# A change to a kernel

A Trainium2 kernel in raw Bass. Each change is traced through the code before it is run; then its result is given, and at the end why.

## The inputs

From the reference program:

~~~python
D_MODEL = 1024
BATCH = 1
SEQ = 256
DEPTH = 1
GRID_W = 64
CTX_LEN = 256
MIX_W = D_MODEL
POOL_W = MIX_W // 2
SSM_W = MIX_W - POOL_W
POOL_WINDOWS = (2, 4, 8, 16)
POOL_GROUPS = len(POOL_WINDOWS)
POOL_GW = POOL_W // POOL_GROUPS
SSM_GROUP = 16
SSM_GROUPS = SSM_W // SSM_GROUP
SSM_STATE = 64
N_EXPERTS = 32
N_EXPERT_GROUPS = 4
EXPERTS_PER_GROUP = N_EXPERTS // N_EXPERT_GROUPS
TOP_K = 2
D_EXPERT = D_MODEL // 2
ROUTE_BLOCK = 128
EPS = 1e-6
DT_MIN = 0.001
DT_MAX = 0.1
N_MOD = 6
kernel_name = "hybrid_pool_s5_moe_prefix_dit"
_drawn_inputs = setup_inputs
def setup_inputs(seed: int = 0) -> dict:
    key = jax.random.key(seed)
    ks = jax.random.split(key, 32)
    nrm = lambda k, shape, s: jax.random.normal(k, shape, jnp.float32) * s
    D = D_MODEL
    G, P, I = SSM_GROUPS, SSM_STATE, SSM_GROUP
    a_im_init = jnp.broadcast_to(math.pi * jnp.arange(P, dtype=jnp.float32), (DEPTH, 2, G, P))
    return {
        "x": nrm(ks[0], (BATCH, SEQ, D), 1.0),
        "c": nrm(ks[1], (BATCH, D), 1.0),
        "ctx": nrm(ks[2], (BATCH, CTX_LEN, D), 1.0),
        "c_ctx": nrm(ks[3], (D,), 1.0),
        "w_mod": nrm(ks[4], (DEPTH, D, N_MOD * D), 0.5 * D ** -0.5),
        "b_mod": nrm(ks[5], (DEPTH, N_MOD * D), 0.02),
        "g_mix": 1.0 + nrm(ks[6], (DEPTH, D), 0.02),
        "g_ffn": 1.0 + nrm(ks[7], (DEPTH, D), 0.02),
        "w_in": nrm(ks[8], (DEPTH, D, MIX_W), D ** -0.5),
        "w_out": nrm(ks[9], (DEPTH, MIX_W, D), MIX_W ** -0.5),
        "w_pool": nrm(ks[10], (DEPTH, POOL_GROUPS, POOL_GW, POOL_GW), POOL_GW ** -0.5),
        "s_pool": 1.0 + nrm(ks[11], (DEPTH, POOL_W), 0.02),
        "ssm_a_re": -0.5 + nrm(ks[12], (DEPTH, 2, G, P), 0.01),
        "ssm_a_im": a_im_init + nrm(ks[13], (DEPTH, 2, G, P), 0.01),
        "ssm_log_dt": jax.random.uniform(ks[14], (DEPTH, 2, G), jnp.float32, math.log(DT_MIN), math.log(DT_MAX)),
        "ssm_b_re": nrm(ks[15], (DEPTH, 2, G, P, I), (2 * I) ** -0.5),
        "ssm_b_im": nrm(ks[16], (DEPTH, 2, G, P, I), (2 * I) ** -0.5),
        "ssm_c_re": nrm(ks[17], (DEPTH, 2, G, I, P), (2 * P) ** -0.5),
        "ssm_c_im": nrm(ks[18], (DEPTH, 2, G, I, P), (2 * P) ** -0.5),
        "ssm_d": nrm(ks[19], (DEPTH, SSM_W), 1.0),
        "w_glu": nrm(ks[20], (DEPTH, SSM_W, SSM_W), SSM_W ** -0.5),
        "b_glu": nrm(ks[21], (DEPTH, SSM_W), 0.02),
        "w_router": nrm(ks[22], (D, N_EXPERTS), D ** -0.5),
        "b_router": nrm(ks[23], (N_EXPERTS,), 0.01),
        "w_gate": nrm(ks[24], (DEPTH, N_EXPERTS, D, D_EXPERT), D ** -0.5),
        "w_up": nrm(ks[25], (DEPTH, N_EXPERTS, D, D_EXPERT), D ** -0.5),
        "w_down": nrm(ks[26], (DEPTH, N_EXPERTS, D_EXPERT, D), D_EXPERT ** -0.5),
        "g_final": 1.0 + nrm(ks[27], (D,), 0.02),
    }
def setup_inputs(seed=0):
    import zlib
    import numpy as np
    out = dict(_drawn_inputs(seed))
    spreads = {}
    factors = {'ctx': 47.864,
     'c_ctx': 29.344,
     'g_mix': 3.061,
     's_pool': 3.651,
     'ssm_a_re': 62.56,
     'ssm_a_im': 19.977,
     'ssm_log_dt': 27.597,
     'ssm_b_re': 24.272,
     'ssm_b_im': 29.68,
     'ssm_c_re': 58.885,
     'ssm_c_im': 23.416,
     'b_glu': 46.817,
     'g_final': 9.646,
     'g_ffn': 4.044}
    for name, (base, spread) in spreads.items():
        noise = np.random.default_rng([zlib.crc32(name.encode()), seed]).standard_normal(out[name].shape)
        drawn = base * np.exp(spread * noise) if base else spread * noise
        out[name] = __import__('jax').numpy.asarray(drawn.astype(out[name].dtype))
    for name, factor in factors.items():
        out[name] = (out[name] * factor).astype(out[name].dtype)
    return out
~~~

## The kernel

This version passes the check below. Parts that the changes do not touch are left out, as marked.

~~~python
from contextlib import ExitStack
import numpy as np
import concourse.bass as bass
from concourse import mybir
ALU = mybir.AluOpType
ACT = mybir.ActivationFunctionType
AX = mybir.AxisListType
F32 = mybir.dt.float32
I32 = mybir.dt.int32
P = 128
GRID = 64
WINDOWS = (2, 4, 8, 16)
L = 8
SG = 16
SLOTS = 64
BIG = 65536.0
HUGE = 1e30
EPS = 1e-6
MAGIC = 12582912.0
TWO_PI = 6.283185307179586
PI_A = 6.28125
PI_B = float(np.float32(int((TWO_PI - PI_A) * 2 ** 21) / 2 ** 21))
PI_C = float(np.float32(TWO_PI - PI_A - PI_B))
C_ID, C_UP, C_ONE, C_IOTA, C_STACK, C_COLS = 0, 128, 256, 384, 512, 544
V_C, V_CC, V_GM, V_GF, V_SP, V_D, V_BG, V_A = 0, 8, 16, 24, 32, 36, 40, 44
V_COLS = V_A + 3 * 32
def shape_constants():
    k = np.zeros((P, C_COLS), np.float32)
    k[:, C_ID:C_ID + P] = np.eye(P)
    k[:, C_UP:C_UP + P] = np.triu(np.ones((P, P)), 1)
    k[:, C_ONE:C_ONE + P] = 1.0
    k[:, C_IOTA:C_IOTA + 2 * SLOTS] = np.arange(2 * SLOTS) % SLOTS
    k[:, C_STACK:C_STACK + 32] = np.tile(np.eye(32), (4, 1))
    return k
def pooling_matrices():
    t = np.arange(P)
    m = np.zeros((P, len(WINDOWS), P), np.float32)
    for g, w in enumerate(WINDOWS):
        row, at = t // GRID, t % GRID
        lo, hi = np.maximum(at - w // 2, 0), np.minimum(at + w // 2, GRID)
        inside = (row[:, None] == row[None, :]) & (at[:, None] >= lo[None, :]) & (at[:, None] < hi[None, :])
        m[:, g] = inside / (hi - lo)[None, :].astype(np.float32) - np.eye(P)
    return m.reshape(P, -1)
def hybrid_block(nc, x, ctx, w_mod, columns, ssm_bc, b_mod_rows, w_in, w_out, w_pool, w_glu, w_router, b_router,
                 w_gate, w_up, w_down, g_final, consts, pool_consts, out):
    D = x.shape[2]
    KD = D // P
    T = x.shape[1]
    NT = T // P
    NE = w_router.shape[1]
    NGRP = 4
    EPG = NE // NGRP
    F = w_gate.shape[3]
    FC = F // P
    NC = T // L
    DG = 32
    GP = 16
    with ExitStack() as stack:
        def sb(name, floats, dt=F32):
            return stack.enter_context(nc.sbuf_tensor(name, [P, floats], dt))
        sems = {}
        def S(name):
            if name not in sems:
                sems[name] = stack.enter_context(nc.semaphore(name))
            return sems[name]
# ... lines 66 to 68 left out
        cb = sb("cb", 4096)
# ... lines 70 to 73 left out
        vt = sb("vt", V_COLS)
# ... lines 75 to 83 left out
        ps = stack.enter_context(nc.psum_tensor("ps", [P, 8, 512], F32))
        ident = cst[:, C_ID:C_ID + P]
        upper = cst[:, C_UP:C_UP + P]
        ones = cst[:, C_ONE:C_ONE + P]
        iota = cst[:, C_IOTA:C_IOTA + 2 * SLOTS]
        stack4 = cst[:, C_STACK:C_STACK + NE]
        wm = [wts[:, 0:2048], wts[:, 2048:4096], r2[:, :]]
        ST = wts[:, 4096:12288].rearrange("p (d r g m) -> p d r g m", d=2, r=2, g=GP)
        WB = wts[:, 12288:12288 + 8192].rearrange("p (k n) -> p k n", k=KD)
        TT = ra[:, 4096:8192].rearrange("p (t n) -> p t n", t=L)
        E = wts[:, 4096:4608]
# ... lines 95 to 104 left out
        SS = wts[:, 20480:24576]
        HP = ra[:, 2048:4096].rearrange("p (r g c) -> p r g c", r=2, g=DG)
        SA = rc[:, :].rearrange("p (d r g s j) -> p d r g s j", d=2, r=2, g=GP, s=L)
        MO = rc[:, :].rearrange("p (d r g n) -> p d r g n", d=2, r=2, g=GP)
        Br = cb[:, 0:1024].rearrange("p (d r g j) -> p d r g j", d=2, r=2, g=GP)
        CT = cb[:, 1024:2048].rearrange("p (d r g j) -> p d r g j", d=2, r=2, g=GP)
        BC = cb[:, 0:2048]
        pmat = cb[:, 0:512].rearrange("p (g t) -> p g t", g=4)
        uP = cb[:, 2048:3072].rearrange("p (t n) -> p t n", t=NT)
        pT = cb[:, 3072:4096].rearrange("p (g t) -> p g t", g=4)
        tmpv = ut[:, 1024:2048].rearrange("p (n w) -> p n w", w=32)
        UTs = ut[:, :].rearrange("p (s q h c) -> p s q h c", s=L, q=4, h=2)
        KS = wts[:, 20480:21504].rearrange("p (d q s j) -> p d q s j", d=2, q=4, s=L)
        KT = ra[:, 2048:3072].rearrange("p (d n) -> p d n", d=2)
        modrow = mr[:, :].rearrange("p (r n) -> p r n", r=3)
        LP = lam[:, :].rearrange("p (k r g) -> p k r g", k=9, r=2)
        PW = pws[:, :].rearrange("p (d r g s) -> p d r g s", d=2, r=2, g=GP)
        silc = sil[:, :].rearrange("p (k m) -> p k m", k=KD)
        MC = mcol[:, :].rearrange("p (v k q) -> p v k q", v=6, k=KD)
        wrt = ut[:, 1024:1024 + KD * NE].rearrange("p (k e) -> p k e", k=KD)
        ysb = rc[:, 0:1024]
        ysum = rc[:, 1024:2048].rearrange("p (q t c) -> p q t c", q=4, t=L)
        G = rc[:, 2048:3072].rearrange("p (q t c) -> p q t c", q=4, t=L)
        sg = rc[:, 3072:4096].rearrange("p (q t c) -> p q t c", q=4, t=L)
        g1b = cb[:, 3072:4096]
        g2b = rc[:, 5120:6144]
        gfb = r2[:, 0:1024]
        x2 = rc[:, 6144:8192].rearrange("p (t d) -> p t d", t=NT)
        xn2 = ra[:, 0:2048].rearrange("p (t d) -> p t d", t=NT)
        h2T = ra[:, 2048:4096].rearrange("p (k t) -> p k t", k=KD)
# ... lines 135 to 138 left out
        PT = cb[:, 0:256]
        oS = cb[:, 256:1280]
        Pm = cb[:, 1280:1536].rearrange("p (t b s) -> p t b s", t=NT, b=2)
        PG = cb[:, 1536:1792].rearrange("p (t b s) -> p t b s", t=NT, b=2)
        rt = cb[:, 2048:4096]
        NCOL = 4 * NE + 4
        posx = ut[:, 0:NT * NCOL].rearrange("p (t e) -> p t e", t=NT)
        wx = ut[:, 512:512 + NT * NCOL].rearrange("p (t e) -> p t e", t=NT)
        A1 = aux[:, 0:16].rearrange("p (k q) -> p k q", q=2)
        A2, sh2 = aux[:, 16:24], aux[:, 24:32]
# ... lines 149 to 153 left out
        def tv(n):
            return vt[:, V_A + 32 * n:V_A + 32 * n + 32] if n <= T_LDT else tmpv[:, n, :]
# ... lines 156 to 172 left out
        u_dram = nc.dram_tensor("u_scratch", [P, 2048], F32).ap()
        block = stack.enter_context(nc.Block())
        def gu_load(eng, b, e, half, which="gate up"):
            k = slice(4 * half, 4 * half + 4)
            for name, dst, src in (("gate", Wg, w_gate), ("up", Wu, w_up)):
                if name in which:
                    eng.dma_start(dst[b][:, k, :],
                                  src[0, e].rearrange("(k p) f -> p k f", p=P)[:, k, :]).then_inc(S(f"gu_in{b}{half}"), 16)
        def down_load(eng, pair):
            for h in range(2):
                for b in range(2):
                    eng.dma_start(Wd[b][:, :, 512 * h:512 * h + 512],
                                  w_down[0, pair(b), :, 512 * h:512 * h + 512].rearrange("(k p) d -> p k d", p=P)).then_inc(S(f"down_in{h}"), 16)
        @block.sync
        def _(sp):
            sp.dma_start(vt[:, :], columns).then_inc(S("vec_in"), 16)
            sp.dma_start(modrow[0:97:32], b_mod_rows.rearrange("j (r n) -> j r n", r=3)).then_inc(S("bmod_in"), 16)
            sp.dma_start(cst[:, :], consts).then_inc(S("cst_in"), 16)
            def mod_chunk(r, k):
                n = r * KD + k
                if n >= 3:
                    sp.wait_ge(S("mod_used"), n - 2)
                sp.dma_start(wm[n % 3], w_mod[0, k * P:(k + 1) * P, 2048 * r:2048 * (r + 1)]).then_inc(S(f"wmod_in{n % 3}"), 16)
            w_in_v = w_in[0].rearrange("(k p) n -> p k n", p=P)
            mod_chunk(0, 0)
            sp.dma_start(BC, ssm_bc).then_inc(S("bc_in"), 16)
            mod_chunk(0, 1)
            mod_chunk(0, 2)
            xv = [ctx[0, 0:P], ctx[0, P:2 * P], x[0, 0:P], x[0, P:2 * P]]
            for t in range(4):
                sp.dma_start(xc[:, t, :], xv[t]).then_inc(S(f"x_in{t}"), 16)
            for k in range(3, KD):
                mod_chunk(0, k)
            sp.dma_start(WB[:, :, 512:1024], w_in_v[:, :, 512:1024]).then_inc(S("win_ssm_in"), 16)
            sp.dma_start(WB[:, :, 0:512], w_in_v[:, :, 0:512]).then_inc(S("win_pool_in"), 16)
            for k in range(5):
                mod_chunk(1, k)
            sp.wait_ge(S("u_out"), 16 * 4)
            for s in range(L):
# ... lines 212 to 227 left out
            for k in range(3):
                mod_chunk(2, k)
            sp.wait_ge(S("mix_pool"), 1)
            sp.wait_ge(S("hp_ready"), 1)
            gu_load(sp, 0, 0, 0, "up")
            gu_load(sp, 0, 0, 1, "up")
            down_load(sp, lambda b: b)
            sp.wait_ge(S("y_mm"), 1)
            for t in range(NT):
                sp.dma_start(x2[:, t, :], x[0, t * P:(t + 1) * P]).then_inc(S(f"xres_in{t}"), 16)
            for k in range(3, KD):
                mod_chunk(2, k)
            sp.wait_ge(S("mod_used"), 3 * KD)
            gu_load(sp, 0, 0, 0, "gate")
            gu_load(sp, 0, 0, 1, "gate")
            sp.wait_ge(S("mix_mm"), 4)
            gu_load(sp, 1, 1, 0)
            gu_load(sp, 1, 1, 1)
            sp.wait_ge(S("passes_ready"), 1)
            last_pair = sp.value_load(pairs[0:1, 0:1], min_val=NE // 2 - 1, max_val=2 * NE - 1)
            with sp.Fori(0, last_pair) as i:
                for b in range(2):
# ... lines 250 to 262 left out
        def _(gp):
            gp.memset(cb[:, 2048:4096], 0.0).then_inc(S("cb_zero"), 1)
            gp.wait_ge(S("mhalf_set"), 1)
            for t in range(4):
                gp.wait_ge(S("ss_ready"), t + 1)
                gp.tensor_scalar(ms[:, t:t + 1], ms[:, t:t + 1], 1.0 / D, EPS, ALU.mult, ALU.add).then_inc(S("ms_ready"), 1)
                gp.wait_ge(S("ms_ready"), t + 1)
                gp.tensor_tensor(rstd[:, t:t + 1], ms[:, t:t + 1], mhalf, ALU.pow).then_inc(S("rstd_ready"), 1)
            gp.wait_ge(S("bc_in"), 16)
            gp.wait_ge(S("cb_zero"), 1)
            for a in range(2):
                for r in range(2):
                    for d in range(2):
                        gp.tensor_scalar(CBv[64 * a:64 * a + 64, d, r, :, 16 * a:16 * a + 16], CT[64 * a:64 * a + 64, d, r],
                                         1.0 if r == 0 else -1.0, None, ALU.mult).then_inc(S("cb_part"), 1)
                        gp.wait_ge(S("cb_part"), 4 * a + 2 * r + d + 1)
            gp.sem_inc(S("cb_ready"), 1)
            gp.wait_ge(S("mod_col"), 1)
            gv = vt[:, V_GM:V_GM + 8].unsqueeze(2).broadcast_to([P, KD, 2])
            gp.tensor_tensor(A1, MC[:, 1, :, :], gv, ALU.mult).then_inc(S("a1_part"), 1)
            gp.wait_ge(S("a1_part"), 1)
            gp.tensor_tensor(A1, A1, gv, ALU.add).then_inc(S("a1_ready"), 1)
            gp.wait_ge(S("sa_ready"), 4)
            gp.dma_start(pmat, pool_consts.rearrange("p (g t) -> p g t", g=4)).then_inc(S("pmat_in"), 16)
            gp.wait_ge(S("pool_mm"), 1)
            gp.dma_start(brb, b_router.rearrange("(a d) -> a d", a=1).broadcast_to([P, NE])).then_inc(S("br_in"), 16)
            gp.wait_ge(S("ysum_ready"), 4)
            gp.dma_start(wrt, w_router.rearrange("(k p) e -> p k e", p=P)).then_inc(S("wr_in"), 16)
            for t in range(2 * NT):
                if t == NT:
                    gp.wait_ge(S("mod_used"), 3 * KD)
                    gp.dma_start(gfb, g_final.rearrange("(a d) -> a d", a=1).broadcast_to([P, D])).then_inc(S("gf_in"), 16)
                gp.wait_ge(S("ms2_ready"), t + 1)
                gp.tensor_tensor(rstd2[:, t:t + 1], ms2[:, t:t + 1], mhalf, ALU.pow).then_inc(S("rstd2_ready"), 1)
        @block.tensor
        def _(pe):
            def mod_chunk(r, k, bank):
                n = r * KD + k
                if k == 0:
                    pe.wait_ge(S("bmod_in"), 16)
                    for j in range(4):
                        pe.matmul(ps[32 * j:32 * j + 32, bank, :], ones[32 * j:32 * j + 1, 0:32],
                                  modrow[32 * j:32 * j + 1, r, :], start=True, stop=False)
                pe.wait_ge(S(f"wmod_in{n % 3}"), 16 * (n // 3 + 1))
                for j in range(4):
                    mm = pe.matmul(ps[32 * j:32 * j + 32, bank, :], silc[:, k, :], wm[n % 3][:, 512 * j:512 * j + 512],
                                   start=False, stop=(k == KD - 1))
                mm.then_inc(S("mod_used"), 1)
            def mod_turn(r, bank):
                pe.wait_ge(S("modrow"), r + 1)
                for b in range(4):
                    mm = pe.transpose(ps[:, bank, 128 * b:128 * b + 128], modrow[:, r, 128 * b:128 * b + 128], ident)
                mm.then_inc(S("mod_t"), 1)
            def turn_sa(d, r):
                pe.wait_ge(S("sa_ready"), 2 * d + r + 1)
                for g4 in range(4):
                    n = 8 * d + 4 * r + g4
                    if n in (8, 9):
                        pe.wait_ge(S("ht_ready_dve" if n % 2 else "ht_ready"), KD)
                    elif n >= 2:
                        pe.wait_ge(S("st_copy"), n - 1)
                    for g in range(4):
                        mm = pe.transpose(ps[:, (n + 1) % 2, 128 * g:128 * g + 128],
                                          SA[:, d, r, 4 * g4 + g].rearrange("p s j -> p (s j)"), ident)
                    mm.then_inc(S("sa_t"), 1)
# ... lines 328 to 336 left out
            for k in range(KD):
                if k == 1:
                    pe.wait_ge(S("mod_col"), 1)
                elif k >= 2:
                    pe.wait_ge(S("ht_ready_dve" if k % 2 else "ht_ready"), 2 * (k // 2))
                for t in range(4):
                    mm = pe.transpose(ps[:, (k + 1) % 2, 128 * t:128 * t + 128], xc[:, t, P * k:P * k + P], ident)
                mm.then_inc(S("x_t"), 1)
            def lag_kernels():
                pe.wait_ge(S("cb_ready"), 1)
                pe.wait_ge(S("st_copy"), 16)
                for d in range(2):
                    for q in range(4):
                        for r in range(2):
                            for g in range(4):
                                mm = pe.matmul(ps[32 * g:32 * g + 32, d, 128 * q:128 * q + 128], CBv[:, d, r, 4 * q + g, :],
                                               SA[:, d, r, 4 * q + g].rearrange("p s j -> p (s j)"),
                                               start=(r == 0), stop=(r == 1), skip_group_check=True)
                    mm.then_inc(S("kk_mm"), 1)
            def turn_kernels():
                pe.wait_ge(S("ks_ready"), 2)
                for d in range(2):
                    for q in range(4):
                        mm = pe.transpose(ps[:, d, 128 * q:128 * q + 128], KS[:, d, q].rearrange("p s j -> p (s j)"), ident)
                    mm.then_inc(S("kt_t"), 1)
            def u_ssm(q):
                if q == 3:
                    pe.wait_ge(S("u_ssm_ev"), 1)
                for k in range(KD):
                    mm = pe.matmul(ps[:, 4 + q % 3, :], WB[:, k, 512 + P * q:512 + P * q + P], hT[:, k, :],
                                   start=(k == 0), stop=(k == KD - 1))
                mm.then_inc(S("u_ssm_mm"), 1)
            def u_pool(t):
                for k in range(KD):
                    mm = pe.matmul(ps[:, t, :], hT[:, k, 256 + P * t:256 + P * t + P], WB[:, k, 0:512],
                                   start=(k == 0), stop=(k == KD - 1))
                mm.then_inc(S("u_pool_mm"), 1)
# ... lines 374 to 417 left out
            for g in range(4):
                for t in range(NT):
                    at = 256 * (g % 2) + P * t
                    mm = pe.matmul(ps[:, 2 + g // 2, at:at + P], uP[:, t, P * g:P * g + P], pmat[:, g, :],
                                   start=True, stop=True, skip_group_check=True)
            mm.then_inc(S("window_mm"), 1)
            pe.wait_ge(S("s_ev"), 8)
            mod_turn(1, 6)
# ... lines 426 to 439 left out
            for g in range(8):
                for q in range(4):
                    grp = 8 * q + g
                    pe.matmul(ps[32 * q:32 * q + 32, 4 + g % 2, 128 * (g // 2):128 * (g // 2) + 128], U8[:, g, q, 1, :],
                              TT[:, :, SG * grp:SG * grp + SG], start=(g < 2), stop=False, skip_group_check=True)
            def spread(v_r, j0, bank):
                for h in range(2):
                    j = j0 + h
                    mm = pe.matmul(ps[:, bank + h, :], ones[32 * j:32 * j + 1, :], modrow[32 * j:32 * j + 1, v_r, :],
                                   start=True, stop=True)
                mm.then_inc(S("spread_mm"), 1)
            pe.wait_ge(S("mod_col"), 2)
            spread(1, 0, 6)
            pe.wait_ge(S("hp_ready"), 1)
            for m in range(4):
                for d in range(2):
                    for r in range(2):
                        for q in range(4):
                            for a in range(2):
                                g = 2 * m + a
                                mm = pe.matmul(ps[32 * q:32 * q + 32, 4 + a, 128 * m:128 * m + 128],
                                               HP[64 * a:64 * a + 64, r, 16 * d + 4 * q + m, :],
                                               MO[64 * a:64 * a + 64, d, r, 4 * q + m, :],
                                               start=False, stop=(d == 1 and r == 1), skip_group_check=True)
            mm.then_inc(S("y_mm"), 1)
            pe.wait_ge(S("ysb_ready"), 1)
            for t in range(L):
                mm = pe.transpose(ps[:, 4 + t // 4, 128 * (t % 4):128 * (t % 4) + 128], ysb[:, P * t:P * t + P], ident)
            mm.then_inc(S("y_t"), 1)
            pe.wait_ge(S("g1_ready"), 1)
            mod_chunk(2, 0, 7)
            mod_chunk(2, 1, 7)
            pe.wait_ge(S("wglu_in"), 16)
            for q in range(4):
                pe.wait_ge(S("gelu"), q + 1)
                if q == 0:
                    pe.wait_ge(S("ysum_ready"), 4)
                for m in range(4):
                    mm = pe.matmul(ps[:, 4 + m // 2, 256 * (m % 2):256 * (m % 2) + 256], wglu[:, q, P * m:P * m + P],
                                   G[:, q].rearrange("p t c -> p (t c)"), start=(q == 0 and m % 2 == 0), stop=(q == 3),
                                   skip_group_check=True)
                    if q == 3 and m % 2:
                        mm.then_inc(S("glu_mm"), 1)
            mod_chunk(2, 2, 7)
            mod_chunk(2, 3, 7)
            pe.wait_ge(S("wo_ssm_in"), 16)
            for n in range(4):
                for k in range(4):
                    if n == 0:
                        pe.wait_ge(S("cat_ssm"), k + 1)
                    mm = pe.matmul(ps[:, n, :], cat[:, 4 + k, P * (n // 2):P * (n // 2) + P],
                                   wo_ssm[:, k, 512 * (n % 2):512 * (n % 2) + 512], start=False, stop=(k == 3))
                mm.then_inc(S("mix_mm"), 1)
                if n in (1, 2):
                    mod_chunk(2, 3 + n, 7)
            mod_chunk(2, 6, 7)
            mod_chunk(2, 7, 7)
            mod_turn(2, 6)
            pe.wait_ge(S("mod_col"), 3)
            for t in range(NT):
                pe.wait_ge(S("xn2_ready"), t + 1)
                for k in range(KD):
                    mm = pe.transpose(ps[:, 4 + k // 2, 256 * (k % 2) + P * t:256 * (k % 2) + P * t + P],
                                      xn2[:, t, P * k:P * k + P], ident)
                    if t == NT - 1:
                        mm.then_inc(S("h2_t"), 1)
            pe.wait_ge(S("wr_in"), 16)
            pe.wait_ge(S("h2_ready_act"), 2)
            for n in range(KD):
                j = n % 4
                pe.wait_ge(S("h2_ready_act" if n < 4 else "h2_ready_dve"), j + 1)
                mm = pe.matmul(ps[32 * j:32 * j + 32, 4, 0:T], wrt[:, n, :], h2T[:, n, :], start=(n < 4), stop=(n >= 4))
            mm.then_inc(S("logit_mm"), 1)
            pe.wait_ge(S("h2_ready_act"), 4)
            pe.wait_ge(S("logit_copy"), 1)
            for t in range(NT):
                mm = pe.matmul(ps[:, 5, NE * t:NE * t + NE], lgT[:, P * t:P * t + P], stack4, start=True, stop=True,
                               skip_group_check=True)
            mm.then_inc(S("logit_sum"), 1)
            pe.wait_ge(S("x2_ready"), NT)
            for n in range(4):
                mm = pe.matmul(ps[:, n, :], ident, x2[:, n // 2, 512 * (n % 2):512 * (n % 2) + 512], start=True, stop=False,
                               skip_group_check=True)
            mm.then_inc(S("x2_mm"), 1)
            spread(2, 2, 6)
            pe.wait_ge(S("score"), 1)
            pe.wait_ge(S("chosen"), 1)
            m0, m1 = msk[:, 0, :], msk[:, 1, :]
            counts = ps[:, 5, 0:3 * NE]
            pe.matmul(counts[:, 0:2 * NE], upper, msk.rearrange("p t e -> p (t e)"), start=True, stop=False, skip_group_check=True)
            pe.matmul(counts[:, NE:3 * NE], ones, m0.unsqueeze(1).broadcast_to([P, 2, NE]), start=False, stop=False,
                      skip_group_check=True)
            pe.matmul(counts[:, 2 * NE:3 * NE], ones, m1, start=False, stop=True, skip_group_check=True).then_inc(S("count_mm"), 1)
            def gather(h):
                for k in range(4):
                    c0 = 512 * h + P * k
                    for t in range(NT):
                        mm = pe.matmul(ps[:, 6 + h, P * k:P * k + P], xn2[:, t, c0:c0 + P], Pm[:, t].rearrange("p b s -> p (b s)"),
                                       start=(t == 0), stop=(t == NT - 1), skip_group_check=True)
                mm.then_inc(S("gather_mm"), 1)
            def scatter():
                for t in range(NT):
                    for h in range(2):
                        pe.matmul(ps[:, 2 * t + h, :], PT[:, P * t:P * t + P], oS[:, 512 * h:512 * h + 512], start=False,
                                  stop=False, skip_group_check=True)
            pe.wait_ge(S("g2_ready"), 1)
            pe.wait_ge(S("slots"), 1)
            gather(0)
            gather(1)
            pe.wait_ge(S("passes_ready"), 1)
            last_pair = pe.value_load(pairs[0:1, 0:1], min_val=NE // 2 - 1, max_val=2 * NE - 1)
            def pair(i, last):
                if last:
                    pe.wait_ge(S("out_copy"), 2 * i + 2)
                    pe.wait_ge(S("pt_copy"), i + 1)
# ... lines 555 to 603 left out
        def _(act):
# ... lines 605 to 622 left out
            def copy_st(d, r):
                for n in range(8 * d + 4 * r, 8 * d + 4 * r + 4):
                    act.wait_ge(S("sa_t"), n + 1)
                    act.copy(ST[:, d, r, 4 * (n % 4):4 * (n % 4) + 4, :],
                             ps[:, (n + 1) % 2, :].rearrange("p (g m) -> p g m", g=4)).then_inc(S("st_copy"), 1)
            copy_st(0, 0)
            copy_st(0, 1)
            def mod_rows(r, bank):
                act.wait_ge(S("mod_used"), KD * (r + 1))
                act.copy(modrow[:, r, :], ps[:, bank, :]).then_inc(S("modrow"), 1)
            def mod_columns(r, bank):
                act.wait_ge(S("mod_t"), r + 1)
                v = ps[:, bank, :].rearrange("p (b j m) -> p b j m", b=4, j=4)[:, :, :, 0:2]
                o = mcol[:, 32 * r:32 * r + 32].rearrange("p (j b q) -> p b j q", j=4, b=4)
                act.copy(o, v).then_inc(S("mod_col"), 1)
            mod_rows(0, 4)
            mod_columns(0, 0)
            act.wait_ge(S("a1_ready"), 1)
            for k in range(0, KD, 2):
                act.wait_ge(S("x_t"), k + 1)
                for q in (1, 0):
                    act.activation(hT[:, k, 256 * (1 - q):256 * (2 - q)], ps[:, (k + 1) % 2, 256 * (1 - q):256 * (2 - q)],
                                   ACT.Identity, bias=MC[:, 0, k, q:q + 1], scale=A1[:, k, q:q + 1]).then_inc(S("ht_ready"), 1)
            def u_evacuate(q):
                act.wait_ge(S("u_ssm_mm"), q + 1)
                for h in range(2):
                    mm = act.copy(UTs[:, :, q, h, :], ps[:, 4 + q % 3, 256 * h:256 * h + 256].rearrange("p (c s) -> p s c", s=L))
                mm.then_inc(S("u_ssm_ev"), 1)
                act.wait_ge(S("u_ssm_ev"), q + 1)
                act.dma_start(u_dram.rearrange("p (s q n) -> p s q n", s=L, q=4)[:, :, q],
                              ut[:, :].rearrange("p (s q n) -> p s q n", s=L, q=4)[:, :, q]).then_inc(S("u_out"), 16)
# ... lines 654 to 659 left out
            for d in range(2):
                act.wait_ge(S("kt_t"), d + 1)
                act.copy(KT[:, d, :], ps[:, d, :]).then_inc(S("kt_ready"), 1)
            u_evacuate(3)
            def up_copy(t):
                act.wait_ge(S("u_pool_mm"), t + 1)
                act.copy(uP[:, t, :], ps[:, t, :]).then_inc(S("uP_copy"), 1)
            up_copy(0)
            for n in range(8):
# ... lines 669 to 680 left out
            mod_rows(1, 7)
            act.wait_ge(S("window_mm"), 1)
            act.copy(pT, ps[:, 2:4, :].rearrange("p a (g t) -> p (a g) t", g=2)).then_inc(S("pT_copy"), 1)
            mod_columns(1, 6)
            act.wait_ge(S("pool_mm"), 1)
            for g in range(4):
                mm = act.activation(cat[:, g, :], ps[:, g // 2, 256 * (g % 2):256 * (g % 2) + 256], ACT.Copy,
                                    scale=vt[:, V_SP + g:V_SP + g + 1])
            mm.then_inc(S("cat_pool"), 1)
            act.wait_ge(S("spread_mm"), 1)
            act.copy(g1b, ps[:, 6:8, :].rearrange("p a n -> p (a n)")).then_inc(S("g1_ready"), 1)
            act.wait_ge(S("y_mm"), 1)
            for a in range(2):
                mm = act.copy(ysb.rearrange("p (t g a i) -> p a g t i", g=4, a=2, t=L)[:, a],
                              ps[:, 4 + a, :].rearrange("p (g t i) -> p g t i", g=4, t=L))
            mm.then_inc(S("ysb_ready"), 1)
# ... lines 697 to 699 left out
            for m in range(4):
                act.wait_ge(S("glu_mm"), m // 2 + 1)
                act.activation(sg[:, m], ps[:, 4 + m // 2, 256 * (m % 2):256 * (m % 2) + 256].rearrange("p (t c) -> p t c", t=L),
                               ACT.Sigmoid, bias=vt[:, V_BG + m:V_BG + m + 1]).then_inc(S("sig_ready"), 1)
            for t in range(NT):
                act.wait_ge(S("x2_ready"), t + 1)
                if t:
                    act.wait_ge(S("ss2_ready"), t)
                act.activation(ra[:, 4096:5120], x2[:, t, :], ACT.Square, accum_out=ms2[:, t:t + 1]).then_inc(S("ss2_ready"), 1)
            mod_rows(2, 7)
            mod_columns(2, 6)
            act.wait_ge(S("a2_ready"), 1)
            for k in range(KD // 2):
                act.wait_ge(S("h2_t"), 2 * (k // 2) + 2)
                act.activation(h2T[:, k, :], ps[:, 4 + k // 2, 256 * (k % 2):256 * (k % 2) + 256], ACT.Identity,
                               bias=MC[:, 3, k, 0:1], scale=A2[:, k:k + 1]).then_inc(S("h2_ready_act"), 1)
            act.wait_ge(S("logit_mm"), 1)
            act.copy(lgT, ps[:, 4, 0:T]).then_inc(S("logit_copy"), 1)
            act.wait_ge(S("logit_sum"), 1)
            act.activation(sc.rearrange("p t e -> p (t e)"), ps[:, 5, 0:2 * NE], ACT.Sigmoid).then_inc(S("score"), 1)
            act.wait_ge(S("spread_mm"), 2)
            act.copy(g2b, ps[:, 6:8, :].rearrange("p a n -> p (a n)")).then_inc(S("g2_ready"), 1)
            act.wait_ge(S("passes_ready"), 1)
            last_pair = act.value_load(pairs[0:1, 0:1], min_val=NE // 2 - 1, max_val=2 * NE - 1)
            act.wait_ge(S("zeroed"), 1)
            act.sem_inc(S("pt_copy"), 1)
            with act.Fori(0, last_pair + 1) as i:
                for b in range(2):
                    act.wait_ge(S("gu_half"), 4 * i + 2 * b + 2)
                    act.copy(gu[:, b, :], ps[:, 4 + b, :]).then_inc(S("gu_copy"), 1)
                for b in range(2):
                    act.wait_ge(S("hid_turn"), 2 * i + b + 1)
                    act.activation(silg[:, b], ps[:, 4 + b, :].rearrange("p (f n) -> p f n", f=FC)[:, :, 0:SLOTS],
                                   ACT.Silu).then_inc(S("silg_ready"), 1)
                act.wait_ge(S("pt_turn"), i + 1)
                act.copy(PT, ps[:, 7, 0:T]).then_inc(S("pt_copy"), 1)
            for t in range(NT):
                act.wait_ge(S("y_ready"), t + 1)
# ... lines 738 to 742 left out
        def _(dve):
            chain = [0]
            def link(ins):
                chain[0] += 1
                ins.then_inc(S("dve_link"), 1)
                dve.wait_ge(S("dve_link"), chain[0])
            def tt(o, a, b, op):
                return dve.tensor_tensor(o, a, b, op)
# ... lines 751 to 813 left out
            dve.sem_inc(S("bbar_ready"), 1)
            def powers_times(dst, pw, m, r, sign_im, done, between=None):
                for d in range(2):
                    for rr in r:
# ... lines 818 to 843 left out
            def modulate_tokens():
                dve.wait_ge(S("a1_ready"), 1)
                for k in range(1, KD, 2):
                    dve.wait_ge(S("x_t"), k + 1)
                    for q in (1, 0):
                        dve.tensor_scalar(hT[:, k, 256 * (1 - q):256 * (2 - q)], ps[:, (k + 1) % 2, 256 * (1 - q):256 * (2 - q)],
                                          A1[:, k, q:q + 1], MC[:, 0, k, q:q + 1], ALU.mult, ALU.add).then_inc(S("ht_ready_dve"), 1)
            powers_times(SA, PW, Br, (0, 1), 1, "sa_ready", modulate_tokens)
            dve.wait_ge(S("x_t"), KD)
# ... lines 853 to 883 left out
            def half(v, h):
                return v.rearrange("p n (x h g) -> p n x h g", x=4, h=2)[:, :, :, h, :]
            def factor(v, h, n):
                return v.rearrange("p (x h g) -> p x h g", x=4, h=2)[:, :, h, :].unsqueeze(1).broadcast_to([P, n, 4, 8])
# ... lines 888 to 914 left out
            def pair(v):
                return v.rearrange("p n (r g) -> p n r g", r=2)
# ... lines 917 to 930 left out
            for k in range(4):
# ... lines 932 to 936 left out
                    tt(b8[:, :, 32 * r:32 * r + 32], Ev[:, :, 32 * (1 - r):32 * (1 - r) + 32],
                       pw_im[k - 1][:, 32 * r:32 * r + 32].unsqueeze(1).broadcast_to([P, 8, 32]), ALU.mult)
                link(tt(a8, Ev, pw_re[k - 1].unsqueeze(1).broadcast_to([P, 8, 64]), ALU.mult))
                link(tt(a8, a8, S4[:, k - 1, 8:16], ALU.add))
                for d in range(2):
                    ins = tt(HPd[d][:, k], pair(a8)[:, :, :, 16 * d:16 * d + 16], pair(b8)[:, :, :, 16 * d:16 * d + 16], ALU.add)
                if k < 3:
                    link(ins)
            ins.then_inc(S("hp_ready"), 1)
            dve.wait_ge(S("y_t"), 1)
            yv = ps[:, 4:6, :].rearrange("p a (t q c) -> p q (a t) c", t=4, q=4)
            for q in range(4):
                dve.scalar_tensor_tensor(ysum[:, q], UTs[:, :, q, 1, :], vt[:, V_D + q:V_D + q + 1], yv[:, q],
                                         ALU.mult, ALU.add).then_inc(S("ysum_ready"), 1)
            for m in range(4):
                dve.wait_ge(S("sig_ready"), m + 1)
                tt(cat[:, 4 + m, :].rearrange("p (c t) -> p t c", t=L), G[:, m], sg[:, m], ALU.mult).then_inc(S("cat_ssm"), 1)
            dve.memset(PT, 0.0)
            link(dve.memset(oS, 0.0))
            dve.sem_inc(S("zeroed"), 1)
            dve.wait_ge(S("g1_ready"), 1)
            def residual(t, at, n):
                tmp = ra[:, 5120 + 1024 * t + at:5120 + 1024 * t + at + n]
                v = ps[:, 2 * t:2 * t + 2, :].rearrange("p a n -> p (a n)")[:, at:at + n]
                link(tt(tmp, v, g1b[:, at:at + n], ALU.mult))
                return tt(x2[:, t, at:at + n], x2[:, t, at:at + n], tmp, ALU.add)
            def norm(t):
                dve.wait_ge(S("ss2_ready"), t + 1)
                dve.tensor_scalar(ms2[:, t:t + 1], ms2[:, t:t + 1], 1.0 / D, EPS, ALU.mult, ALU.add).then_inc(S("ms2_ready"), 1)
                dve.wait_ge(S("rstd2_ready"), t + 1)
                dve.tensor_scalar(xn2[:, t, :], x2[:, t, :], rstd2[:, t:t + 1], None, ALU.mult).then_inc(S("xn2_ready"), 1)
            dve.wait_ge(S("mix_mm"), 2)
            dve.wait_ge(S("xres_in0"), 16)
            residual(0, 0, D).then_inc(S("x2_ready"), 1)
            norm(0)
            dve.wait_ge(S("mix_mm"), 3)
            dve.wait_ge(S("xres_in1"), 16)
            link(residual(1, 0, 512))
            dve.wait_ge(S("mix_mm"), 4)
            residual(1, 512, 512).then_inc(S("x2_ready"), 1)
            norm(1)
            dve.wait_ge(S("mod_col"), 3)
            dve.tensor_copy(sh2, MC[:, 3, :, 0]).then_inc(S("sh2_ready"), 1)
            dve.scalar_tensor_tensor(A2, MC[:, 4, :, 0], 1.0, vt[:, V_GF:V_GF + 8], ALU.add, ALU.mult).then_inc(S("a2_ready"), 1)
            dve.wait_ge(S("a2_ready"), 1)
            dve.wait_ge(S("sh2_ready"), 1)
            for k in range(KD // 2, KD):
                dve.wait_ge(S("h2_t"), 2 * (k // 2) + 2)
                dve.tensor_scalar(h2T[:, k, :], ps[:, 4 + k // 2, 256 * (k % 2):256 * (k % 2) + 256], A2[:, k:k + 1], sh2[:, k:k + 1], ALU.mult,
                                  ALU.add).then_inc(S("h2_ready_dve"), 1)
            link(dve.tensor_scalar(rank, iota[:, 0:NE], -1.0, float(NE), ALU.mult, ALU.add))
            dve.wait_ge(S("br_in"), 16)
            dve.wait_ge(S("score"), 1)
            link(tt(sel, sc, brb.unsqueeze(1).broadcast_to([P, NT, NE]), ALU.add))
            for t in range(NT):
                for g in range(NGRP):
                    ins = dve.max(top8[:, t, g, :], sel[:, t, EPG * g:EPG * g + EPG])
            link(ins)
            link(tt(gs, top8[:, :, :, 0], top8[:, :, :, 1], ALU.add))
            def first_best(dst, score, rank, n):
                link(dve.tensor_reduce(best, score, AX.X, ALU.max))
                for t in range(NT):
                    ins = dve.scalar_tensor_tensor(dst[:, t], score[:, t], best[:, t:t + 1], rank, ALU.is_equal, ALU.mult)
                link(ins)
                link(dve.tensor_reduce(best, dst, AX.X, ALU.max))
                link(tt(dst, dst, best.unsqueeze(2).broadcast_to([P, NT, n]), ALU.is_equal))
# ... lines 1003 to 1018 left out
            iota4 = iota.rearrange("p (b s) -> p b s", b=2).unsqueeze(1).broadcast_to([P, NT, 2, SLOTS])
            def columns(v, at):
                return v[:, :, at].unsqueeze(3).broadcast_to([P, NT, 2, SLOTS])
            def modulate(n):
                for h in range(2):
                    k = slice(4 * h, 4 * h + 4)
                    dve.wait_ge(S("gather_mm"), n + h + 1)
                    tt(xm[:, k], ps[:, 6 + h, :].rearrange("p (k s) -> p k s", k=4),
                       A2[:, k].unsqueeze(2).broadcast_to([P, 4, 2 * SLOTS]), ALU.mult).then_inc(S("xm_scaled"), 1)
                    dve.wait_ge(S("xm_scaled"), n + h + 1)
                    tt(xm[:, k], xm[:, k], sh2[:, k].unsqueeze(2).broadcast_to([P, 4, 2 * SLOTS]), ALU.add).then_inc(S("xm_ready"), 1)
            link(dve.tensor_scalar(sel, msk, -BIG, BIG, ALU.mult, ALU.add))
            dve.wait_ge(S("count_mm"), 1)
# ... lines 1032 to 1048 left out
            def pair_slots(i, last):
                tt(PG, iota4, columns(posx, bass.ds(2 * i, 2)), ALU.is_equal).then_inc(S("onehot"), 1)
                if not last:
                    tt(Pm, iota4, columns(posx, bass.ds(2 * i + 2, 2)), ALU.is_equal).then_inc(S("slots"), 1)
                dve.wait_ge(S("onehot"), i + 1)
                tt(PG, PG, columns(wx, bass.ds(2 * i, 2)), ALU.mult).then_inc(S("gates"), 1)
            def pair_hidden(i):
                for b in range(2):
                    dve.wait_ge(S("silg_ready"), 2 * i + b + 1)
                    tt(hid[:, b], silg[:, b], ps[:, 4 + b, :].rearrange("p (f n) -> p f n", f=FC)[:, :, SLOTS:2 * SLOTS],
                       ALU.mult).then_inc(S("hid_ready"), 1)
            def pair_out(i):
                for h in range(2):
                    dve.wait_ge(S("down_mm"), 2 * i + h + 1)
                    tt(oS[:, 512 * h:512 * h + 512], ps[:, 4 + h, :], g2b[:, 512 * h:512 * h + 512], ALU.mult).then_inc(S("out_copy"), 1)
            dve.sem_inc(S("out_copy"), 2)
            dve.wait_ge(S("g2_ready"), 1)
            with dve.Fori(0, last_pair) as i:
                pair_slots(i, False)
# ... lines 1068 to 1082 left out
_AS_THEY_COME = ("x", "ctx", "w_mod", "w_in", "w_out", "w_pool", "w_glu", "w_router", "b_router", "w_gate", "w_up",
                 "w_down", "g_final")
_ORDER = ("x", "ctx", "w_mod", "columns", "ssm_bc", "b_mod_rows", "w_in", "w_out", "w_pool", "w_glu", "w_router",
# ... lines 1086 to 1089 left out
    def by_state(v):
        return v.reshape(2, 16, 2, 64).transpose(2, 3, 0, 1).reshape(P, 32)
# ... lines 1092 to 1103 left out
def kernel(**inputs):
# ... lines 1105 to 1108 left out
    for name, a in lay_out(inputs).items():
        arrays[f"in_{name}"] = a
        args.append(nc.dram_tensor(f"in_{name}", a.shape, mybir.dt.from_np(a.dtype), kind="ExternalInput").ap())
    shape = inputs["x"].shape
    args.append(nc.dram_tensor("out_x", shape, F32, kind="ExternalOutput").ap())
# ... lines 1114 to 1117 left out
~~~

## The check

Each version is built for the chip and then run in the instruction-level simulator with its race detector on. The run must end, and the outputs must be finite and agree with the reference within bounds. A version can fail by a data race, a semaphore race, a deadlock, NaN or inf, wrong values, a read of memory that it has not written, or a refusal by the build. The simulator fills memory that was never written with NaN and refuses most reads of bytes that still belong to an earlier tile.

## Change 1, to the kernel above

~~~diff
--- before.py
+++ after.py
@@ -122,6 +122,7 @@
         silc = sil[:, :].rearrange("p (k m) -> p k m", k=KD)
         MC = mcol[:, :].rearrange("p (v k q) -> p v k q", v=6, k=KD)
         wrt = ut[:, 1024:1024 + KD * NE].rearrange("p (k e) -> p k e", k=KD)
+        acc = cb[:, 0:2048]
         ysb = rc[:, 0:1024]
         ysum = rc[:, 1024:2048].rearrange("p (q t c) -> p q t c", q=4, t=L)
         G = rc[:, 2048:3072].rearrange("p (q t c) -> p q t c", q=4, t=L)
@@ -190,7 +191,9 @@
             sp.dma_start(cst[:, :], consts).then_inc(S("cst_in"), 16)
             def mod_chunk(r, k):
                 n = r * KD + k
-                if n >= 3:
+                if n >= 2 * KD + 3:
+                    sp.wait_ge(S("mod2_used"), n - 2 * KD - 2)
+                elif n >= 3:
                     sp.wait_ge(S("mod_used"), n - 2)
                 sp.dma_start(wm[n % 3], w_mod[0, k * P:(k + 1) * P, 2048 * r:2048 * (r + 1)]).then_inc(S(f"wmod_in{n % 3}"), 16)
             w_in_v = w_in[0].rearrange("(k p) n -> p k n", p=P)
@@ -237,7 +240,7 @@
                 sp.dma_start(x2[:, t, :], x[0, t * P:(t + 1) * P]).then_inc(S(f"xres_in{t}"), 16)
             for k in range(3, KD):
                 mod_chunk(2, k)
-            sp.wait_ge(S("mod_used"), 3 * KD)
+            sp.wait_ge(S("mod2_used"), KD)
             gu_load(sp, 0, 0, 0, "gate")
             gu_load(sp, 0, 0, 1, "gate")
             sp.wait_ge(S("mix_mm"), 4)
@@ -290,7 +293,7 @@
             gp.dma_start(wrt, w_router.rearrange("(k p) e -> p k e", p=P)).then_inc(S("wr_in"), 16)
             for t in range(2 * NT):
                 if t == NT:
-                    gp.wait_ge(S("mod_used"), 3 * KD)
+                    gp.wait_ge(S("mod2_used"), KD)
                     gp.dma_start(gfb, g_final.rearrange("(a d) -> a d", a=1).broadcast_to([P, D])).then_inc(S("gf_in"), 16)
                 gp.wait_ge(S("ms2_ready"), t + 1)
                 gp.tensor_tensor(rstd2[:, t:t + 1], ms2[:, t:t + 1], mhalf, ALU.pow).then_inc(S("rstd2_ready"), 1)
@@ -466,9 +469,6 @@
             for t in range(L):
                 mm = pe.transpose(ps[:, 4 + t // 4, 128 * (t % 4):128 * (t % 4) + 128], ysb[:, P * t:P * t + P], ident)
             mm.then_inc(S("y_t"), 1)
-            pe.wait_ge(S("g1_ready"), 1)
-            mod_chunk(2, 0, 7)
-            mod_chunk(2, 1, 7)
             pe.wait_ge(S("wglu_in"), 16)
             for q in range(4):
                 pe.wait_ge(S("gelu"), q + 1)
@@ -480,8 +480,6 @@
                                    skip_group_check=True)
                     if q == 3 and m % 2:
                         mm.then_inc(S("glu_mm"), 1)
-            mod_chunk(2, 2, 7)
-            mod_chunk(2, 3, 7)
             pe.wait_ge(S("wo_ssm_in"), 16)
             for n in range(4):
                 for k in range(4):
@@ -490,15 +488,27 @@
                     mm = pe.matmul(ps[:, n, :], cat[:, 4 + k, P * (n // 2):P * (n // 2) + P],
                                    wo_ssm[:, k, 512 * (n % 2):512 * (n % 2) + 512], start=False, stop=(k == 3))
                 mm.then_inc(S("mix_mm"), 1)
-                if n in (1, 2):
-                    mod_chunk(2, 3 + n, 7)
-            mod_chunk(2, 6, 7)
-            mod_chunk(2, 7, 7)
-            mod_turn(2, 6)
-            pe.wait_ge(S("mod_col"), 3)
+            pe.wait_ge(S("mod2_used"), KD)
+            pe.wait_ge(S("sig_ready"), 4)
+            for k in range(KD):
+                j, at = k // 4, P * (k % 4)
+                pe.matmul(ps[:, 5, k:k + 1], acc[:, P * k:P * k + P], ones[:, 0:1], start=True, stop=False,
+                          skip_group_check=True)
+                mm = pe.matmul(ps[:, 5, k:k + 1], modrow[32 * j:32 * j + 1, 2, at:at + P], ones[32 * j:32 * j + 1, 0:1],
+                               start=False, stop=True, skip_group_check=True)
+            mm.then_inc(S("scale_mm"), 1)
+            pe.wait_ge(S("g1_ready"), 1)
+            for h in range(2):
+                j = 2 + h
+                pe.matmul(ps[:, 6 + h, :], ones, acc[:, 1024 + 512 * h:1536 + 512 * h], start=True, stop=False)
+                mm = pe.matmul(ps[:, 6 + h, :], ones[32 * j:32 * j + 1, :], modrow[32 * j:32 * j + 1, 2, :], start=False, stop=True)
+            mm.then_inc(S("gate_mm"), 1)
+            pe.wait_ge(S("a2_ready"), 1)
             for t in range(NT):
                 pe.wait_ge(S("xn2_ready"), t + 1)
                 for k in range(KD):
+                    if t == 0 and k == 4:
+                        pe.wait_ge(S("g2_ready"), 1)
                     mm = pe.transpose(ps[:, 4 + k // 2, 256 * (k % 2) + P * t:256 * (k % 2) + P * t + P],
                                       xn2[:, t, P * k:P * k + P], ident)
                     if t == NT - 1:
@@ -521,7 +531,6 @@
                 mm = pe.matmul(ps[:, n, :], ident, x2[:, n // 2, 512 * (n % 2):512 * (n % 2) + 512], start=True, stop=False,
                                skip_group_check=True)
             mm.then_inc(S("x2_mm"), 1)
-            spread(2, 2, 6)
             pe.wait_ge(S("score"), 1)
             pe.wait_ge(S("chosen"), 1)
             m0, m1 = msk[:, 0, :], msk[:, 1, :]
@@ -542,7 +551,7 @@
                     for h in range(2):
                         pe.matmul(ps[:, 2 * t + h, :], PT[:, P * t:P * t + P], oS[:, 512 * h:512 * h + 512], start=False,
                                   stop=False, skip_group_check=True)
-            pe.wait_ge(S("g2_ready"), 1)
+            pe.wait_ge(S("h2_ready_dve"), 4)
             pe.wait_ge(S("slots"), 1)
             gather(0)
             gather(1)
@@ -706,8 +715,8 @@
                 if t:
                     act.wait_ge(S("ss2_ready"), t)
                 act.activation(ra[:, 4096:5120], x2[:, t, :], ACT.Square, accum_out=ms2[:, t:t + 1]).then_inc(S("ss2_ready"), 1)
-            mod_rows(2, 7)
-            mod_columns(2, 6)
+            act.wait_ge(S("gate_mm"), 1)
+            act.copy(g2b, ps[:, 6:8, :].rearrange("p a n -> p (a n)")).then_inc(S("g2_ready"), 1)
             act.wait_ge(S("a2_ready"), 1)
             for k in range(KD // 2):
                 act.wait_ge(S("h2_t"), 2 * (k // 2) + 2)
@@ -717,8 +726,6 @@
             act.copy(lgT, ps[:, 4, 0:T]).then_inc(S("logit_copy"), 1)
             act.wait_ge(S("logit_sum"), 1)
             act.activation(sc.rearrange("p t e -> p (t e)"), ps[:, 5, 0:2 * NE], ACT.Sigmoid).then_inc(S("score"), 1)
-            act.wait_ge(S("spread_mm"), 2)
-            act.copy(g2b, ps[:, 6:8, :].rearrange("p a n -> p (a n)")).then_inc(S("g2_ready"), 1)
             act.wait_ge(S("passes_ready"), 1)
             last_pair = act.value_load(pairs[0:1, 0:1], min_val=NE // 2 - 1, max_val=2 * NE - 1)
             act.wait_ge(S("zeroed"), 1)
@@ -943,17 +950,30 @@
                 if k < 3:
                     link(ins)
             ins.then_inc(S("hp_ready"), 1)
+            def mod_sum(k):
+                n = 2 * KD + k
+                dve.wait_ge(S(f"wmod_in{n % 3}"), 16 * (n // 3 + 1))
+                w = silc[:, k, 0:1]
+                if k == 0:
+                    dve.tensor_scalar(acc, wm[n % 3], w, None, ALU.mult).then_inc(S("mod2_used"), 1)
+                else:
+                    dve.wait_ge(S("mod2_used"), k)
+                    dve.scalar_tensor_tensor(acc, wm[n % 3], w, acc, ALU.mult, ALU.add).then_inc(S("mod2_used"), 1)
+            dve.wait_ge(S("window_mm"), 1)
+            dve.wait_ge(S("hp_ready"), 1)
+            for k in range(3):
+                mod_sum(k)
             dve.wait_ge(S("y_t"), 1)
             yv = ps[:, 4:6, :].rearrange("p a (t q c) -> p q (a t) c", t=4, q=4)
             for q in range(4):
                 dve.scalar_tensor_tensor(ysum[:, q], UTs[:, :, q, 1, :], vt[:, V_D + q:V_D + q + 1], yv[:, q],
                                          ALU.mult, ALU.add).then_inc(S("ysum_ready"), 1)
+            mod_sum(3)
             for m in range(4):
                 dve.wait_ge(S("sig_ready"), m + 1)
                 tt(cat[:, 4 + m, :].rearrange("p (c t) -> p t c", t=L), G[:, m], sg[:, m], ALU.mult).then_inc(S("cat_ssm"), 1)
-            dve.memset(PT, 0.0)
-            link(dve.memset(oS, 0.0))
-            dve.sem_inc(S("zeroed"), 1)
+            for k in range(4, KD):
+                mod_sum(k)
             dve.wait_ge(S("g1_ready"), 1)
             def residual(t, at, n):
                 tmp = ra[:, 5120 + 1024 * t + at:5120 + 1024 * t + at + n]
@@ -974,16 +994,20 @@
             link(residual(1, 0, 512))
             dve.wait_ge(S("mix_mm"), 4)
             residual(1, 512, 512).then_inc(S("x2_ready"), 1)
+            dve.wait_ge(S("scale_mm"), 1)
+            dve.tensor_copy(sh2, MC[:, 3, :, 0]).then_inc(S("sh2_ready"), 1)
+            dve.scalar_tensor_tensor(A2, ps[:, 5, 0:KD], 1.0, vt[:, V_GF:V_GF + 8], ALU.add, ALU.mult).then_inc(S("a2_ready"), 1)
             norm(1)
-            dve.wait_ge(S("mod_col"), 3)
-            dve.tensor_copy(sh2, MC[:, 3, :, 0]).then_inc(S("sh2_ready"), 1)
-            dve.scalar_tensor_tensor(A2, MC[:, 4, :, 0], 1.0, vt[:, V_GF:V_GF + 8], ALU.add, ALU.mult).then_inc(S("a2_ready"), 1)
             dve.wait_ge(S("a2_ready"), 1)
             dve.wait_ge(S("sh2_ready"), 1)
             for k in range(KD // 2, KD):
                 dve.wait_ge(S("h2_t"), 2 * (k // 2) + 2)
                 dve.tensor_scalar(h2T[:, k, :], ps[:, 4 + k // 2, 256 * (k % 2):256 * (k % 2) + 256], A2[:, k:k + 1], sh2[:, k:k + 1], ALU.mult,
                                   ALU.add).then_inc(S("h2_ready_dve"), 1)
+            dve.wait_ge(S("gate_mm"), 1)
+            dve.memset(PT, 0.0)
+            link(dve.memset(oS, 0.0))
+            dve.sem_inc(S("zeroed"), 1)
             link(dve.tensor_scalar(rank, iota[:, 0:NE], -1.0, float(NE), ALU.mult, ALU.add))
             dve.wait_ge(S("br_in"), 16)
             dve.wait_ge(S("score"), 1)
~~~

### Trace

1. Hunks in order.
- `acc = cb[:, 0:2048]` is a new view.
- Sync `mod_chunk`: for n >= 19 the wait becomes `mod2_used >= n - 18`. The wait before the "gate" `gu_load`s becomes `mod2_used >= 8`.
- Pool: the wait before the `gfb` load becomes `mod2_used >= 8`.
- PE: `mod_chunk(2, *, 7)`, `mod_turn(2, 6)`, the early `g1_ready` wait, the `mod_col` 3 wait and `spread(2,2,6)` go. Column sums into bank 5 (`scale_mm`) and banks 6 and 7 (`gate_mm`) arrive, with waits on `a2_ready` and `g2_ready`. The wait before `gather(0)` becomes `h2_ready_dve >= 4`.
- ACT: `mod_rows(2)` and `mod_columns(2)` go, and the `g2b` copy moves earlier.
- DVE: `mod_sum` is added, the PT/oS zeroing moves after `gate_mm`, and `A2` reads bank 5 and moves before `norm(1)`.

2. Is the algebra the same? For r=2, `w_mod` columns 4096:6144 are v=4 (scale) and v=5 (gate). `mod_sum` gives acc[p,n] = sum over k of w[128k+p, 4096+n] * silc[p,k,0]. Column m=0 is right, because `mod_columns` keeps m 0:2 and the old code used q=0 for x. `acc[:, P*k:P*k+P]` as lhsT against `ones[:, 0:1]` sums over p and puts channel m on partition m, as `A2` needs. `ones` as lhsT gives the gate sum on every partition.

3. Bias. Row 32j of `modrow[:, 2, :]` holds bias columns 512j:512j+512 from the `b_mod_rows` DMA. k=0 uses j=0, at=0; k=5 uses j=1, at=128; k=7 uses j=1, at=384. Gate uses j=2,3. The overwrite by `mod_rows(2, 7)` is gone, so these rows still hold the bias. PE waited on `bmod_in` much earlier.

4. Bank 5 groups. Each k has `start=True` then `start=False` on one column. By the Trainium skill's PSUM page, the next k's start clears the bits of the whole bank but not its data. Column k is finished by then, so its sum survives. For h=0,1 the gate groups lie in separate banks, 6 and 7.

5. DMA counts. n=16 targets slot 1, whose loads are 1,4,7,10,13,16, so 96 = 16*(16//3+1). n=18 is slot 0's seventh load, 112. n=19 waits `mod2_used >= 1`, meaning the k=0 read of slot 1 is finished. n=20 waits 2, and the last, n=23, waits 5, whose slot 2 was read by k=4 (n=20). n=16,17,18 still wait `mod_used` 14, 15, 16, all reachable from the two remaining PE rounds. These waits leave at most one load per slot in flight.

6. Can those loads deadlock? Sync issues n=16..18 before waiting on `hp_ready`, and DVE consumes them after its own `hp_ready`. n=19 comes after `y_mm`, which needs only PE work after `hp_ready`. `mod_sum(3)` stands before `cat_ssm`, and `y_mm` does not depend on `cat_ssm`. n=20..23 need counts 2..5, which come from earlier sums. This closes.

7. Who else owns cb 0:2048 when k=0 writes it? `Br` is read by DVE. `CT` is read by Pool, whose `cb_part` wait reaches 8 before it issues the `pmat` DMA. `pmat` is read by the window matmuls, and DVE does `wait_ge(S("window_mm"), 1)`. DVE's own earlier reads precede `wait_ge(S("hp_ready"), 1)`. `uP`, `pT` and `g1b` start at 2048 or above. Each later in-place sum waits `mod2_used >= k`, which gives the same-engine completion that the vector page asks for.

8. And the later owners? PT 0:256 and oS 256:1280 are zeroed after `wait_ge(S("gate_mm"), 1)`, incremented on the last matmul. Scale reads of acc precede it in PE order, and the TensorE page says matmuls complete in order. Pm and PG are DVE writes after that. ACT still waits `zeroed` before raising `pt_copy`. PE's later oS reads sit behind counts raised after the linked memset.

9. Does the removed `mod_col` 3 wait leave `MC[:, 3]` unordered on DVE? v=3 comes from `mod_columns(1, 6)`, `mod_col` 2. PE waits `mod_col` 2 before `spread(1, 0, 6)`, and DVE then waits `scale_mm`, so the order is transitive. ACT's own read follows its `gate_mm` wait.

10. PSUM conflicts. Bank 5 was read by the sigmoids, and PE waits `sig_ready >= 4`. Banks 6 and 7 were read for `g1b`, and PE waits `g1_ready` before the gate sums. DVE reads bank 5 for `A2`, and PE waits `a2_ready` before any transpose into banks 4 and 5. ACT reads banks 6 and 7 for `g2b`, and the t=0, k=4 transpose is the first into bank 6, right behind `g2_ready`. Before `gather(0)`, `h2_ready_dve >= 4` covers DVE's reads of banks 6 and 7. Earlier reads of bank 7 by `mod_rows(1, 7)` are behind the `mod_col` 2 wait.

11. Cross-engine cycle around the norms? DVE: residual 0, `norm(0)`, residual 1, `x2_ready` 2, then waits `scale_mm`. PE reaches `scale_mm` from `mod2_used` 8 and `sig_ready` 4, both already past. ACT does both Squares (x2_ready 1, 2) before waiting `gate_mm`, which PE gives without DVE. DVE `norm(1)` gets `ss2_ready` 2, and Pool at t=1 needs only `ms2_ready` 2. At t=NT Pool waits `mod2_used` 8, reached before the residuals. No cycle appears.

12. `g2b` = rc 5120:6144 is written earlier. The overlapping `MO` was read by matmuls ending in `y_mm`, long before `gate_mm`. ysb, ysum, G and sg end at 4096, and x2 starts at 6144. Uses by names in the omitted view lines cannot be checked.

13. Legality. `A2` takes one PSUM input and one SBUF input on DVE. `mod_sum` has two SBUF inputs, both at partition 0. Matmuls read SBUF and write at most 512 floats in one bank. Single-row operands at partition 32j are a form that `spread` also takes. `gfb` in r2 waits for all eight sums.

14. Forecast: the riskiest new access is the reuse of cb 0:2048 as `acc`, closed by `window_mm` and `hp_ready` in front and `gate_mm` behind. Every printed edge closes, so a pass is expected. The remaining doubt lies in the omitted views and waits.

Verdict before the run: it passes the check (chance of passing: 85 in 100).

### Result

The version failed with a data race.

~~~text
PsumBankConflict: PSUM bank conflict (core 0): PE WRITE(ps) and the earlier PE WRITE(ps) both use PSUM bank 5, partitions 0-31, and nothing orders them: the earlier instruction is PE instruction #662 and engine PE is only synchronized with PE instructions through #638. PSUM collision: two Tensor Engine matmuls from different row tiles (stationary operands at SBUF partitions 0 and 32, tiling mode 32x128) write the same PSUM bank quadrant (partitions 0-127 and 0-127) without ordering. The PE array runs different row tiles of one tiling mode concurrently; on trn2 this is NRT error 1004 (PSUM_COLLISION) at 4 or more fp32 columns per matmul and silently wrong sums at 1-2 columns.
Prior Instruction I-1059 :  PE Matmult out=[dt.float32@ps_set+2563:[[4096, 128], [1, 1]]] in=[dt.float32@cst_set+256:[[544, 1], [1, 1]], dt.float32@mr_set+1408:[[1536, 1], [1, 128]]] start_tensor_calc=False stop_tensor_calc=True tile_size=(32, 128) tile_position=(0, 0) 
Current Instruction I-1061 :  PE Matmult out=[dt.float32@ps_set+2564:[[4096, 128], [1, 1]]] in=[dt.float32@cst_set+17664:[[544, 1], [1, 1]], dt.float32@mr_set+50176:[[1536, 1], [1, 128]]] start_tensor_calc=False stop_tensor_calc=True tile_size=(32, 128) tile_position=(32, 0) 
~~~

## Trying a fix

The message names two PE writes to bank 5. The prior one writes ps+2563, column 3, from modrow at mr+1408, tile position (0, 0): the bias matmul of k=3. The current one writes column 4 from mr+50176 = 32*1536 + 1024, tile position (32, 0): the bias matmul of k=4, where `j = k // 4` becomes 1. The added scale loop moves to another row tile within one bank. Queue order does not separate the two, and the full-array `acc` matmul between them is not counted as ordering. PE is known complete only through #638, before #662. A completion wait between k=3 and k=4 is needed; it covers k=0..2 as well. The gate rows use separate banks, after `g1_ready`. `scale_mm` can carry the halfway count, so DVE must then wait for 2.

~~~diff
--- before.py
+++ after.py
@@ -493,8 +493,12 @@
             for k in range(KD):
                 j, at = k // 4, P * (k % 4)
+                if k == 4:
+                    pe.wait_ge(S("scale_mm"), 1)
                 pe.matmul(ps[:, 5, k:k + 1], acc[:, P * k:P * k + P], ones[:, 0:1], start=True, stop=False,
                           skip_group_check=True)
                 mm = pe.matmul(ps[:, 5, k:k + 1], modrow[32 * j:32 * j + 1, 2, at:at + P], ones[32 * j:32 * j + 1, 0:1],
                                start=False, stop=True, skip_group_check=True)
+                if k == 3:
+                    mm.then_inc(S("scale_mm"), 1)
             mm.then_inc(S("scale_mm"), 1)
             pe.wait_ge(S("g1_ready"), 1)
@@ -995,5 +999,5 @@
             dve.wait_ge(S("mix_mm"), 4)
             residual(1, 512, 512).then_inc(S("x2_ready"), 1)
-            dve.wait_ge(S("scale_mm"), 1)
+            dve.wait_ge(S("scale_mm"), 2)
             dve.tensor_copy(sh2, MC[:, 3, :, 0]).then_inc(S("sh2_ready"), 1)
             dve.scalar_tensor_tensor(A2, ps[:, 5, 0:KD], 1.0, vt[:, V_GF:V_GF + 8], ALU.add, ALU.mult).then_inc(S("a2_ready"), 1)
~~~

PE waits for the k=3 bias matmul before it starts k=4, so every bias write from row tile 0 has landed before row tile 32 touches bank 5. The second `scale_mm` increment follows that wait, and DVE now waits for both, so its read of `A2`'s source still follows all eight columns. The wait depends only on earlier PE work and cannot close a cycle. The remaining risk is a fault in `g2b` or `acc` reuse against left-out views, which the first message may have hidden. Chance of passing: 83 in 100.

The patched version passed the check.

The passing run confirms the cause and that one completion wait is enough for the check; the patched version was not run on a chip. The patch cures the fault. The wait also holds back the 128-row `acc` matmul of k=4, and could stand just before that k's bias matmul. "A completion wait between k=3 and k=4 is needed" is too strong, since a bank per row tile would also do.

## Why change 1 failed

The deciding rule is in the message and on the Trainium skill's PSUM page: different row tiles of one tiling mode may not write one bank and quadrant unordered. Before the change, `mod_chunk` gave each row tile its own quadrant and `spread` its own bank.

The page and message give silently wrong sums at 1-2 columns, the width here. The runs here do not show whether the 128-row matmul in between keeps the two apart on a chip.

The trace in hindsight. Step 4 looked at bank 5 only for `has_written` bits: "the next k's start clears the bits of the whole bank". Step 10 looked at it only between engines. Step 13 then closed the operands with "Single-row operands at partition 32j are a form that `spread` also takes". It assumed the likeness carried over without comparing banks.

`spread` writes `ps[:, bank + h, :]` for `j = j0 + h`, a bank for each row tile, as the new gate sums do. The bias rows in `mod_chunk` write `ps[32 * j:32 * j + 32, bank, :]`, one quadrant each. The new loop keeps bank and partitions while `j` changes. Writing out the two sides of that switch would have shown it.

Step 11 is also loose: PE's `gate_mm` does need DVE, through `mod2_used` 8, though those sums stand before the residuals in DVE order, so no cycle follows. Step 14's "Every printed edge closes" is false, since nothing orders the two bias matmuls at the switch.

To carry over. When added matmuls contract over a partition slice such as `32 * j:32 * j + 1`, list row tile, bank and quadrant for each and check that no two row tiles of one tiling mode write one bank and quadrant without a wait for the earlier write's completion or an explicit drain between them, an intervening 128-row matmul not being counted as one by the checker.
